# A change to a kernel

A Trainium2 kernel in Tile. Each change is traced through the code before it is run; then its result is given, and at the end why.

## The inputs

From the reference program:

~~~python
D_MODEL = 1024
BATCH = 1
SEQ = 512
DEPTH = 2
N_A_LAYERS = DEPTH // 2
N_B_LAYERS = DEPTH - N_A_LAYERS
CHUNK = 128
A_WIDTH = D_MODEL
A_GROUPS = 8
A_GROUP_DIM = A_WIDTH // A_GROUPS
HEAD_DIM = 64
N_Q_HEADS = D_MODEL // HEAD_DIM
N_KV_HEADS = 4
GQA_GROUP = N_Q_HEADS // N_KV_HEADS
WINDOW = 128
BLOCK = 128
D_FF = 2816
CONV_WIDTH = 3
PLE_DIM = 256
EPS = 1e-6
kernel_name = "yoco_gmlp_swa_sink_hybrid"
_drawn_inputs = setup_inputs
def setup_inputs(seed: int = 0) -> dict:
    key = jax.random.key(seed)
    ks = jax.random.split(key, 26)
    f32 = jnp.float32
    def nrm(k, shape, scale):
        return jax.random.normal(k, shape, f32) * scale
    def gain(k, shape):
        return 1.0 + 0.02 * jax.random.normal(k, shape, f32)
    d = D_MODEL
    return {
        "x": nrm(ks[0], (BATCH, SEQ, d), 1.0),
        "p": nrm(ks[1], (DEPTH, BATCH, SEQ, PLE_DIM), 1.0),
        "norm_mix": gain(ks[2], (DEPTH, d)),
        "norm_ffn": gain(ks[3], (DEPTH, d)),
        "norm_ple": gain(ks[4], (DEPTH, d)),
        "norm_kv": gain(ks[5], (d,)),
        "norm_final": gain(ks[6], (d,)),
        "a_w_in": nrm(ks[7], (N_A_LAYERS, d, 2 * A_WIDTH), d ** -0.5),
        "a_norm_v": gain(ks[8], (N_A_LAYERS, A_WIDTH)),
        "a_w_s": nrm(ks[9], (N_A_LAYERS, A_GROUPS, CHUNK, CHUNK), CHUNK ** -0.5),
        "a_b_s": 1.0 + nrm(ks[10], (N_A_LAYERS, A_GROUPS, CHUNK), 0.02),
        "a_w_out": nrm(ks[11], (N_A_LAYERS, A_WIDTH, d), A_WIDTH ** -0.5),
        "w_kv": nrm(ks[12], (d, 2 * N_KV_HEADS * HEAD_DIM), d ** -0.5),
        "b_w_q": nrm(ks[13], (N_B_LAYERS, d, N_Q_HEADS * HEAD_DIM), d ** -0.5),
        "b_sinks": nrm(ks[14], (N_B_LAYERS, N_Q_HEADS), 0.5),
        "b_w_o": nrm(ks[15], (N_B_LAYERS, N_Q_HEADS * HEAD_DIM, d), (N_Q_HEADS * HEAD_DIM) ** -0.5),
        "f_w_up": nrm(ks[16], (DEPTH, d, 2 * D_FF), d ** -0.5),
        "f_conv_w": nrm(ks[17], (DEPTH, CONV_WIDTH, 2 * D_FF), CONV_WIDTH ** -0.5),
        "f_conv_b": nrm(ks[18], (DEPTH, 2 * D_FF), 0.01),
        "f_w_down": nrm(ks[19], (DEPTH, D_FF, d), D_FF ** -0.5),
        "ple_w_in": nrm(ks[20], (DEPTH, PLE_DIM, d), PLE_DIM ** -0.5),
        "ple_w_gate": nrm(ks[21], (DEPTH, d, d), d ** -0.5),
        "ple_b_gate": nrm(ks[22], (DEPTH, d), 0.01),
    }
def setup_inputs(seed=0):
    import zlib
    import numpy as np
    out = dict(_drawn_inputs(seed))
    spreads = {}
    factors = {'norm_mix': 3.428,
     'norm_ffn': 3.746,
     'norm_ple': 64.0,
     'norm_kv': 8.0,
     'norm_final': 7.486,
     'a_norm_v': 7.98,
     'a_b_s': 5.419,
     'b_sinks': 22.768,
     'f_conv_b': 7.294,
     'ple_b_gate': 64.0}
    for name, (base, spread) in spreads.items():
        noise = np.random.default_rng([zlib.crc32(name.encode()), seed]).standard_normal(out[name].shape)
        drawn = base * np.exp(spread * noise) if base else spread * noise
        out[name] = __import__('jax').numpy.asarray(drawn.astype(out[name].dtype))
    for name, factor in factors.items():
        out[name] = (out[name] * factor).astype(out[name].dtype)
    return out
~~~

## The kernel

This version passes the check below. Parts that the changes do not touch are left out, as marked.

~~~python
from contextlib import ExitStack
import concourse.bass as bass
import concourse.tile as tile
from concourse import mybir
from concourse._compat import with_exitstack
from concourse.masks import make_identity
F32 = mybir.dt.float32
F32R = mybir.dt.float32r
AF = mybir.ActivationFunctionType
ALU = mybir.AluOpType
P = 128
D = 1024
S = 512
KD = D // P
NC = S // P
FF = 2816
NJ = FF // P
PARTS = [(0, 8), (8, 15), (15, 22)]
SLOTS = 9
N = S // 2
HEADS = 16
HD = 64
GROUPS = 4
GQ = HEADS // GROUPS
EPS = 1e-6
FAR = 1e37
VEC = {}
# ... lines 28 to 35 left out
NVEC = _at
UNIT = 1024
WBUFS = 4
FIRST = [(0, 0, 1), (1, 0, 1), (0, 1, 2), (1, 1, 2), (0, 2, 4), (0, 4, 8), (1, 2, 4), (1, 4, 8)]
IDLE = 9
@with_exitstack
def tile_yoco(ctx: ExitStack, tc: tile.TileContext, t, out: bass.AP, out_b: bass.AP):
    nc = tc.nc
    const = ctx.enter_context(tc.tile_pool(name="const", bufs=1))
    hp = ctx.enter_context(tc.tile_pool(name="hp", bufs=1))
    xp = ctx.enter_context(tc.tile_pool(name="xp", bufs=1))
    ap = ctx.enter_context(tc.tile_pool(name="arena", bufs=1))
    wp = ctx.enter_context(tc.tile_pool(name="wp", bufs=1))
    mp = ctx.enter_context(tc.tile_pool(name="mp", bufs=1))
    tp = ctx.enter_context(tc.tile_pool(name="tp", bufs=2))
    mmp = ctx.enter_context(tc.tile_pool(name="mmp", bufs=8, space=bass.MemoryType.PSUM))
    def psum(name):
        return mmp.tile([P, S], F32, tag="mm", name=name)
    pieces, paired = [], set()
    def plan(ap_, n, cols, own=None):
        if own and len(own) > 1:
            m = n // len(own)
            cuts = [(q * m, m) for q in range(len(own))]
        else:
            m = n if n <= UNIT else (n // cols + 1) // 2 * cols
            cuts = [(0, m), (m, n - m)] if m < n else [(0, n)]
        pieces.append((ap_, n, cuts, own))
    def plan_cols(w, n_chunks, kk, cols=256, k0=0):
        for c in range(n_chunks):
            plan(w[c, :, k0 * cols : (k0 + kk) * cols], kk * cols, cols)
    def plan_pair(w, k0, k1, own=None):
        paired.add(len(pieces))
        plan(w[:, :, k0 * 256 : k1 * 256].rearrange("c p m -> p c m"), (k1 - k0) * S, S, own)
    def plan_ffn(l):
        for i, (j0, j1) in enumerate(PARTS):
            if i == 0:
                plan_cols(t["w_up"][l], j1, KD)
            else:
                plan_cols(t["w_up"][l, j0 + 1 : j1], j1 - j0 - 1, KD)
            if i + 1 < len(PARTS):
                plan_cols(t["w_up"][l, j1 : j1 + 1], 1, KD)
            else:
                plan(t["pT"][l], 2 * S, S, own=[(mp, "m4", "m5")])
                plan_cols(t["w_pin"][l], 2, 4)
            plan_cols(t["w_down"][l], 4, j1 - j0, k0=j0)
    for q, k0, k1 in FIRST:
        plan_pair(t["w_v"][2 * q : 2 * q + 2], k0, k1)
    plan_cols(t["w_u"], 4, KD)
    plan_cols(t["w_out"], 4, KD)
    plan_ffn(0)
    plan_cols(t["w_gate"][0], 4, KD)
    plan_cols(t["w_kv"][0:1], 1, KD)
    plan_cols(t["w_q"][0:1], 1, KD)
    plan_cols(t["w_kv"][1:2], 1, KD)
    plan_cols(t["w_q"][1:4], 3, KD)
    plan_cols(t["w_o"], 4, KD)
    plan_ffn(1)
    free = [j % SLOTS for j in range(NJ, NJ + 8)]
    for c in range(2):
        for k0 in (0, 4):
            plan_pair(t["w_gate"][1, 2 * c : 2 * c + 2], k0, k0 + 4,
                      [(ap, f"ah{q}", f"al{q}") for q in free[k0 : k0 + 4]] if c else None)
    units = [(i, q, lo, n) for i, p in enumerate(pieces) for q, (lo, n) in enumerate(p[2])]
    raws, ready = {}, {}
    state = {"raw": 0, "unit": 0, "next": 0, "tags": [0, 1, 2], "turn": 0, "pt": 0}
    def load(upto, queue=nc.sync):
        while state["raw"] < min(upto, len(pieces)):
            j = state["raw"]
            a, m = pieces[j][:2]
            tags = state["tags"]
            r = wp.tile([P, 2 * UNIT], F32, tag=f"r{tags[state['turn'] % len(tags)]}", bufs=1, name=f"wraw{j}")
            state["turn"] += 1
            queue.dma_start(r[:, :m].rearrange("p (c m) -> p c m", c=2) if j in paired else r[:, :m], a)
            raws[j] = r
            state["raw"] += 1
    def pump(upto):
        while state["unit"] < min(upto, len(units)):
            i, q, lo, n = units[state["unit"]]
            load(i + 1)
            u = state["unit"]
            own = pieces[i][3]
            if own:
                pool, *tags = own[q]
                wh, wl = (pool.tile([P, n], F32R, tag=tg, name=f"own{u}_{tg}") for tg in tags)
            else:
                wh = wp.tile([P, UNIT], F32R, tag="wh", bufs=WBUFS, name=f"wh{u}")
                wl = wp.tile([P, UNIT], F32R, tag="wl", bufs=WBUFS, name=f"wl{u}")
            if i in paired:
                whole = raws[i][:, : pieces[i][1]].rearrange("p (c k n) -> p k c n", c=2, n=256)
                src = whole[:, lo // S : (lo + n) // S]
                hi, low = (x[:, :n].rearrange("p (k c n) -> p k c n", c=2, n=256) for x in (wh, wl))
            else:
                src, hi, low = raws[i][:, lo : lo + n], wh[:, :n], wl[:, :n]
            if u == 0:
                nc.vector.tensor_copy(hi, src)
            else:
                nc.scalar.copy(hi, src)
            nc.vector.tensor_sub(low, src, hi.bitcast(F32))
            ready[u] = (wh, wl, n)
            state["unit"] += 1
    def take():
        u = state["next"]
        pump(u + 1)
        state["next"] += 1
        return ready.pop(u)
    def chunk(cols, kk, ahead=WBUFS):
        pump(state["next"] + ahead)
        parts = []
        while len(parts) < kk:
            wh, wl, n = take()
            parts += [(wh, wl, j * cols) for j in range(n // cols)]
        assert len(parts) == kk
        return parts
    def mm3(ps, parts, xs, c0, n=P, first=True, last=True):
        for k, ((wh, wl, off), (xh, xl)) in enumerate(zip(parts, xs)):
            a, b = off + c0, off + c0 + n
            st = first and k == 0
            en = last and k == len(parts) - 1
            nc.tensor.matmul(ps, wh[:, a:b], xh, start=st, stop=False)
            nc.tensor.matmul(ps, wh[:, a:b], xl, start=False, stop=False)
            nc.tensor.matmul(ps, wl[:, a:b], xh, start=False, stop=en)
    def mm3t(ps, xs, parts, c0, n, tok, first=True, last=True):
        for k, ((wh, wl, off), (xh, xl)) in enumerate(zip(parts, xs)):
            a, b = off + c0, off + c0 + n
            s = slice(tok * P, (tok + 1) * P)
            st = first and k == 0
            en = last and k == len(parts) - 1
            nc.tensor.matmul(ps, xh[:, s], wh[:, a:b], start=st, stop=False)
            nc.tensor.matmul(ps, xl[:, s], wh[:, a:b], start=False, stop=False)
            nc.tensor.matmul(ps, xh[:, s], wl[:, a:b], start=False, stop=en)
    vec = const.tile([P, NVEC], F32, name="vec")
    def v(name, i):
        c = VEC[name] + i
        return vec[:, c : c + 1]
    h = [hp.tile([P, S], F32, tag=f"h{k}", name=f"h{k}") for k in range(KD)]
    nc.sync.dma_start(vec[:, :KD], t["vec"][:, :KD])
    load(1, nc.scalar)
    for c in range(2):
        nc.sync.dma_start(h[0][:, c * N : (c + 1) * N], t["xT"][0][:, c * N : (c + 1) * N])
    load(2)
    nc.sync.dma_start(h[1], t["xT"][1])
    load(3)
    nc.sync.dma_start(h[2], t["xT"][2])
    nc.sync.dma_start(h[3], t["xT"][3])
    load(4)
    for k in range(4, KD):
        nc.sync.dma_start(h[k], t["xT"][k])
        if k == 5:
            load(5)
    nc.sync.dma_start(vec[:, KD:], t["vec"][:, KD:])
    idle = tp.tile([P, P], F32R, tag="sq", name="idle")
    nc.vector.memset(idle.bitcast(F32), 1.0)
    one = const.tile([P, 1], F32, name="one")
    nc.vector.memset(one, 1.0)
    ones = const.tile([P, P], F32R, name="ones")
    nc.vector.tensor_copy(ones, one.to_broadcast([P, P]))
    nc.scalar.activation(const.tile([P, 1], F32, name="warm"), one, AF.Copy, scale=one)
    ps = psum("idle").rearrange("p (a b) -> p a b", a=4)
# ... lines 194 to 196 left out
    mean = const.tile([P, 1], F32, name="mean")
    nc.vector.memset(mean, 1.0 / D)
    minus_half = const.tile([P, NC], F32, name="minus_half")
    nc.vector.memset(minus_half, -0.5)
    ident = const.tile([P, P], F32, name="ident")
    make_identity(nc, ident)
    alike = const.tile([P, 4, 32], F32, name="alike")
    for q in range(4):
        s = slice(32 * q, 32 * (q + 1))
        nc.vector.tensor_scalar_mul(alike[s], ident[s, s].rearrange("p (o t) -> p o t", o=1).to_broadcast([32, 4, 32]),
                                    1.0 / D)
    def split_scaled(src, g, hi, lo):
        nc.scalar.activation(hi, src, AF.Copy, scale=g)
        nc.vector.scalar_tensor_tensor(lo, src, g, hi.bitcast(F32), op0=ALU.mult, op1=ALU.subtract)
    def split(src, hi, lo):
        nc.scalar.copy(hi, src)
        nc.vector.tensor_sub(lo, src, hi.bitcast(F32))
    def xtiles(pool, pre, tags):
        res = []
        for k in range(KD):
            hi = pool.tile([P, S], F32R, tag=f"{tags}h{k}", name=f"{pre}h{k}")
            lo = pool.tile([P, S], F32R, tag=f"{tags}l{k}", name=f"{pre}l{k}")
            res.append((hi, lo))
        return res
    class Norm:
        def __init__(self, name, gains):
            self.name = name
            self.xs = [(xtiles(pool, f"{name}{i}", tags), g) for i, (pool, tags, g) in enumerate(gains)]
            self.acc = self.quarter = None
        def split(self, k, i):
            xs, g = self.xs[i]
            split_scaled(h[k], g(k), *xs[k])
        def square(self, k, eng=None):
            sq = tp.tile([P, S], F32, tag="sq", name=f"{self.name}sq{k}")
            nc.scalar.activation(sq, h[k], AF.Square)
            if self.acc is None:
                self.acc = sq
            else:
                acc = tp.tile([P, S], F32, tag="acc", name=f"{self.name}acc{k}")
                (eng or nc.gpsimd).tensor_add(acc, self.acc, sq)
                self.acc = acc
        def take(self, k):
            self.split(k, 0)
            self.square(k, nc.vector if k == KD - 1 else None)
        def turn(self):
            sq = tp.tile([P, S], F32, tag="sq", name=f"{self.name}turn")
            nc.vector.transpose(sq, self.acc)
            self.quarter = const.tile([P, S // 32], F32, tag="quarter", bufs=1, name=f"{self.name}quarter")
            nc.vector.tensor_reduce(self.quarter, sq.rearrange("p (b f) -> p b f", f=32),
                                    axis=mybir.AxisListType.X, op=ALU.add)
        def begin(self):
            if self.quarter is None:
                self.turn()
            ps = psum(f"{self.name}ms")[:, : S // 32]
            nc.tensor.matmul(ps, alike.rearrange("p a b -> p (a b)"), self.quarter, start=True, stop=True)
            ms = ps.rearrange("p (c r) -> p r c", r=4)
            self.rt = inv_root([(slice(32 * r, 32 * (r + 1)), ms[32 * r : 32 * (r + 1), r, :]) for r in range(4)],
                               self.name, n=NC)
            return self.rt
        def rstd(self):
            r = tp.tile([P, S], F32, tag="rstd", name=f"{self.name}rstd")
            nc.scalar.copy(r, spread(self.rt, NC, self.name))
            return r
    def inv_root(ms, name, scale=1.0, n=None):
        if n is None:
            n = ms.shape[1]
            ms = [(slice(None), ms)]
        m = const.tile([P, n], F32, tag=f"ms{n}", bufs=2, name=f"{name}m")
        for some, x in ms:
            nc.vector.tensor_scalar(m[some, :], x, scale, EPS, op0=ALU.mult, op1=ALU.add)
        r = const.tile([P, n], F32, tag=f"rt{n}", bufs=2, name=f"{name}rt")
        nc.gpsimd.tensor_tensor(r, m, minus_half[:, :n], op=ALU.pow)
        return r
    def spread(r, n, name):
        dh = tp.tile([P, n, P], F32R, tag="acc", name=f"{name}dh")
        dl = tp.tile([P, n, P], F32R, tag="acc", name=f"{name}dl")
        ps = psum(f"{name}sp")[:, : n * P]
        rh = const.tile([P, n], F32R, tag=f"rh{n}", bufs=1, name=f"{name}rh")
        nc.vector.tensor_copy(rh, r)
        rl = const.tile([P, n], F32, tag=f"rl{n}", bufs=1, name=f"{name}rl")
# ... lines 277 to 280 left out
        for d, st, en in ((dh, True, False), (dl, False, True)):
            nc.tensor.matmul(ps, ones, d.rearrange("p a b -> p (a b)"), start=st, stop=en)
        return ps
    def slope(hd):
        return 2.0 ** (-8.0 * (hd + 1) / HEADS)
    def gain(name, l=0):
        return lambda k: v(name, l * KD + k)
    def dense_add(xs, kk, norm):
        for c in range(4):
            parts = chunk(256, kk)
            for j in range(2):
                m = 2 * c + j
                ps = psum(f"d{m}")
                mm3(ps, parts, xs, j * P)
                nc.vector.tensor_add(h[m], h[m], ps)
                if norm is not None:
                    norm.take(m)
    def ffn(l, norm, nxt):
        xs = norm.xs[0][0]
        rstds = []
        def up(j):
# ... lines 302 to 309 left out
            for s, ps in enumerate(pss):
                hs = tp.tile([P, S], F32, tag="hs", name=f"hs{j}_{s}")
# ... lines 312 to 314 left out
                c = tp.tile([P, S], F32, tag=f"c{s}", name=f"c{j}_{s}")
# ... lines 316 to 319 left out
            a = tp.tile([P, S], F32, tag="sg", name=f"a{j}")
            nc.scalar.activation(a, cs[0], AF.Silu)
            nc.vector.tensor_mul(a, a, cs[1])
            hi = ap.tile([P, S], F32R, tag=f"ah{j % SLOTS}", name=f"ah{j}")
            lo = ap.tile([P, S], F32R, tag=f"al{j % SLOTS}", name=f"al{j}")
            split(a, hi, lo)
            return hi, lo
        act = [up(0)]
        pe = None
        for i, (j0, j1) in enumerate(PARTS):
            act += [up(j) for j in range(j0 + 1, j1)]
            last = j1 == NJ
            if last:
                pe = ple_in_both() if l else ple_in(l)
            nact = [] if last else [up(j1)]
            dense_add(act, j1 - j0, nxt if last else None)
            act = nact
        return pe
    def ple_in(l):
        pw = chunk(S, 2)
        px = [(a[:, o : o + S], b[:, o : o + S]) for a, b, o in pw]
        pe = []
        for c in range(2):
            parts = chunk(256, 4)
            for q in range(2):
                pq = mp.tile([P, 2, S], F32, tag=f"m{2 * c + q}", name=f"pe{c}_{q}")
                for j in range(2):
                    ps = psum(f"pin{c}_{q}_{j}")
                    mm3(ps, parts[2 * q : 2 * q + 2], px, j * P)
                    nc.scalar.copy(pq[:, j, :], ps)
                    pe.append(pq[:, j, :])
        return pe
    def ple_in_both():
# ... lines 353 to 356 left out
        for c in range(2):
            parts = chunk(256, 4)
            pf = mp.tile([P, 4, N], F32, tag=f"m{c}", name=f"pef{c}")
# ... lines 360 to 365 left out
            for i in range(2):
                if c == 0:
                    tok.append(mp.tile([P, D], F32, tag=f"m{2 + i}", name=f"pet{i}"))
# ... lines 369 to 376 left out
    def ple(l, norm, nxt, pe):
        xs = norm.xs[0][0]
        rstd, held = None, []
        for c in range(4):
            parts = chunk(256, KD)
            for j in range(2):
# ... lines 383 to 387 left out
                if c or j:
                    for m, ps in held:
                        z = tp.tile([P, S], F32, tag="hs", name=f"z{m}")
                        nc.vector.tensor_mul(z, ps, rstd)
                        sg = tp.tile([P, S], F32, tag="sg", name=f"gs{m}")
# ... lines 393 to 399 left out
    zv = [mp.tile([P, D], F32, tag=f"m{c}", name=f"zv{c}") for c in range(NC)]
    vps = [[psum(f"v{q}_{c}") for c in range(NC)] for q in range(2)]
    def rows_in(k):
        if k:
            n0.split(k, 0)
        else:
            for c in range(2):
                s = slice(c * N, (c + 1) * N)
                split_scaled(h[0][:, s], v("norm_mix", 0), *(x[:, s] for x in xs[0]))
# ... lines 409 to 433 left out
    near = const.tile([P, P], F32, name="near")
    nc.gpsimd.iota(near, pattern=[[1, P]], base=0, channel_multiplier=-1, allow_small_or_imprecise_dtypes=True)
    back = const.tile([P, P], F32, name="back")
    nc.gpsimd.memset(back, -1.0 * P)
    nc.gpsimd.affine_select(out=back, in_=back, pattern=[[1, P]], compare_op=ALU.is_ge,
                            fill=0.0, base=-1, channel_multiplier=-1)
    far = const.tile([P, P], F32, name="far")
    nc.gpsimd.tensor_add(far, near, back)
    nc.gpsimd.affine_select(out=near, in_=near, pattern=[[-1, P]], compare_op=ALU.is_ge,
                            fill=-FAR, base=0, channel_multiplier=1)
    own = const.tile([P, P], F32, name="own")
    nc.gpsimd.memset(own, 1.0)
    nc.gpsimd.affine_select(out=own, in_=own, pattern=[[-1, P]], compare_op=ALU.is_ge,
                            fill=0.0, base=0, channel_multiplier=1)
    qscale = const.tile([P, KD], F32, name="qscale")
    for hd in range(HEADS):
        nc.gpsimd.memset(qscale[hd % 2 * HD : (hd % 2 + 1) * HD, hd // 2 : hd // 2 + 1], 1.0 / (8.0 * slope(hd)))
    wsT = mp.tile([P, 8, P], F32, tag="m4", name="wsT")
    nc.sync.dma_start(wsT, t["wsT"])
    bS = mp.tile([P, 8, P], F32, tag="m5", name="bS")
    nc.sync.dma_start(bS.rearrange("p a b -> p (a b)"), t["b_s"].partition_broadcast(P))
    sink = const.tile([P, HEADS], F32, name="sink")
    nc.sync.dma_start(sink, t["sinks"].partition_broadcast(P))
    nsink = const.tile([P, HEADS], F32, name="nsink")
    nc.gpsimd.tensor_scalar_mul(nsink, sink, -1.0)
    nc.gpsimd.affine_select(out=wsT, in_=wsT, pattern=[[0, 8], [1, P]], compare_op=ALU.is_ge,
                            fill=0.0, base=0, channel_multiplier=-1)
    ssv = const.tile([P, NC, 2], F32, name="ssv")
    for q in range(2):
        for c in range(NC):
            z = zv[c][:, q * S : (q + 1) * S]
            nc.scalar.activation(z, vps[q][c], AF.Gelu_apprx_tanh, scale=rt[:, c : c + 1])
            sq = tp.tile([P, S], F32, tag="sq", name=f"vsq{q}_{c}")
# ... lines 467 to 469 left out
    sv = const.tile([P, NC], F32, name="sv")
    nc.vector.tensor_reduce(sv, ssv, axis=mybir.AxisListType.X, op=ALU.add)
    rv = inv_root(sv, "v", 1.0 / D)
    for c in range(NC):
        nc.vector.tensor_scalar_mul(zv[c], zv[c], rv[:, c : c + 1])
    us = []
    for c in range(4):
# ... lines 477 to 480 left out
        for j in range(2):
            m = 2 * c + j
            ps = ups[j]
            z = tp.tile([P, S], F32, tag="hs", name=f"uz{m}")
            nc.vector.tensor_mul(z, ps, rstd)
            u = tp.tile([P, S], F32, tag="sg", name=f"u{m}")
# ... lines 487 to 491 left out
            s = tp.tile([P, S], F32, tag="c0", name=f"s{m}")
# ... lines 493 to 496 left out
            hi = ap.tile([P, S], F32R, tag=f"ah{m}", name=f"ush{m}")
            lo = ap.tile([P, S], F32R, tag=f"al{m}", name=f"usl{m}")
            split(u, hi, lo)
            us.append((hi, lo))
    nf = Norm("nf0", [(xp, "x", gain("norm_ffn", 0))])
    dense_add(us, KD, nf)
    dram = ctx.enter_context(tc.tile_pool(name="dram", bufs=1, space=bass.MemoryType.DRAM))
    lines = dram.tile([KD, 2, P], F32, name="lines")
    turned = const.tile([KD, 2, P], F32, name="turned")
    ps = psum("turned")
# ... lines 507 to 509 left out
    nc.vector.tensor_copy(turned, ps[:KD, : 2 * P].rearrange("m (i p) -> m i p", i=2))
    nc.sync.dma_start(lines, turned)
    npl = Norm("np0", [(xp, "x", gain("norm_ple", 0))])
    pe = ffn(0, nf, npl)
# ... lines 514 to 516 left out
    at = ctx.enter_context(tc.tile_pool(name="at", bufs=1))
    kh = [mp.tile([P, 2, S], F32R, tag=f"m{j}", name=f"kh{j}") for j in range(2)]
    kl = [mp.tile([P, 2, S], F32R, tag=f"m{2 + j}", name=f"kl{j}") for j in range(2)]
    sides = [slice(0, HD), slice(HD, P)]
    parts = chunk(256, KD)
    kps = [psum(f"k{j}") for j in range(2)]
    for k0, k1 in ((0, 6), (6, KD)):
        for j in range(2):
            mm3(kps[j], parts[k0:k1], xkv[k0:k1], j * P, first=k0 == 0, last=k1 == KD)
    for k in range(KD):
        nm.split(k, 1)
        if k == 3:
            nm.turn()
    rt = nm.begin()
    state["tags"] = [0, 1]
    parts = chunk(256, KD)
    qps = [psum(f"q0_{j}") for j in range(2)]
# ... lines 534 to 536 left out
    for j in range(2):
        kf = tp.tile([P, S], F32, tag="acc", name=f"kf{j}")
        nc.vector.tensor_mul(kf, kps[j], rstd)
        for e in range(2):
            nc.scalar.copy(kh[j][sides[e], e, :], kf[sides[e], :])
            nc.sync.dma_start(kh[j][sides[1 - e], e, :].bitcast(F32), kh[j][sides[e], e, :].bitcast(F32))
        for e in range(2):
            nc.vector.tensor_sub(kl[j][sides[e], e, :], kf[sides[e], :], kh[j][sides[e], e, :].bitcast(F32))
            nc.sync.dma_start(kl[j][sides[1 - e], e, :].bitcast(F32), kl[j][sides[e], e, :].bitcast(F32))
    def queries(ps, g, j):
        qf = tp.tile([P, S], F32, tag="sq", name=f"qf{g}_{j}")
        m = 2 * g + j
        nc.vector.scalar_tensor_tensor(qf, ps, qscale[:, m : m + 1], rstd, op0=ALU.mult, op1=ALU.mult)
        res = [tp.tile([P, S], F32R, tag=("hs", "sg", "c0", "c1")[2 * j + e], name=f"q{g}_{j}_{e}")
               for e in range(2)]
        if g == 0:
            for e, q in enumerate(res):
                me, it = sides[e], sides[1 - e]
                nc.scalar.copy(q[me, :], qf[me, :])
                nc.vector.tensor_sub(q[it, :], qf[me, :], q[me, :].bitcast(F32))
            return res
        hi = tp.tile([P, S], F32, tag="acc", name=f"qhi{g}_{j}")
        nc.scalar.copy(hi.bitcast(F32R), qf)
        nc.vector.tensor_sub(qf.bitcast(F32R), qf, hi)
        for e, q in enumerate(res):
            me, it = sides[e], sides[1 - e]
            nc.sync.dma_start(q[me, :].bitcast(F32), hi[me, :])
            nc.sync.dma_start(q[it, :].bitcast(F32), qf[me, :])
        return res
    qs = {0: []}
    for j in range(2):
        qs[0] += queries(qps[j], 0, j)
    vt = wp.tile([P, NC, GROUPS, 2, HD], F32R, tag="r2", bufs=1, name="vt")
    nrt = const.tile([P, NC], F32, name="nrt")
    nc.vector.tensor_scalar_mul(nrt, rt, -1.0)
    prs = mp.tile([P, 2, GQ, P + 1], F32, tag="m4", name="prs")
    diffs, vdt = [], {}
    def differences():
        for g in range(GROUPS):
            pool, tag = (ap, f"ah{5 + g}") if g < GROUPS - 1 else (mp, "m5")
            diffs.append(pool.tile([P, NC - 1, 2, HD], F32R, tag=tag, name=f"diff{g}"))
        for g in range(GROUPS):
            for c in range(1, NC):
                dh, dl = (diffs[g][:, c - 1, x, :] for x in range(2))
                src = vdt[c][:, g * HD : (g + 1) * HD]
                nc.gpsimd.tensor_copy(dh, src)
                nc.gpsimd.tensor_sub(dl, src, dh.bitcast(F32))
    box = {}
    def values(c):
        if c == 0:
            box["v"] = chunk(256, KD)
        ps = psum(f"vv{c}")
# ... lines 589 to 594 left out
        if c:
            d = vdt[c] = tp.tile([P, 2 * P], F32, tag="rstd" if c == 3 else "acc", name=f"vd{c}")
# ... lines 597 to 600 left out
    def project(g, j, k0, k1):
        if j == 0 and k0 == 0:
            box["q"] = chunk(256, KD, ahead=2)
            qs[g] = []
        if k0 == 0:
            box["qp"] = psum(f"q{g}_{j}")
        mm3(box["qp"], box["q"][k0:k1], xq[k0:k1], j * P, first=k0 == 0, last=k1 == KD)
        if k1 == KD:
            qs[g] += queries(box["qp"], g, j)
    def merge(m, k0, k1):
        if m // 2 not in box:
            box[m // 2] = chunk(256, KD, ahead=2)
        if k0 == 0:
            box[f"o{m}"] = psum(f"o{m}")
        mm3(box[f"o{m}"], box[m // 2][k0:k1], o2[k0:k1], m % 2 * P, first=k0 == 0, last=k1 == KD)
        box[f"k{m}"] = k1
    def more():
        pump(state["unit"] + 1)
    beside = {
        -1: [(values, 0), (values, 1), (values, 2), (values, 3), (differences,)],
        0: [(project, 1, 0, 0, 8), (more,)],
        1: [(project, 1, 1, 0, 8), (more,)],
        2: [(project, 2, 0, 0, 4)],
        3: [(project, 2, 0, 4, 8), (more,)],
        4: [(project, 2, 1, 0, 4), (more,)],
        5: [(project, 2, 1, 4, 8)],
        6: [(project, 3, 0, 0, 4), (more,)],
        7: [(project, 3, 0, 4, 8), (more,)],
        8: [(project, 3, 1, 0, 4)],
        9: [(project, 3, 1, 4, 8)],
        10: [(merge, 0, 0, 3), (more,)],
        11: [(merge, 0, 3, 4), (merge, 1, 0, 2), (more,)],
        12: [(merge, 1, 2, 4), (merge, 2, 0, 1)],
        13: [(merge, 2, 1, 4)],
        14: [(merge, 0, 4, 6), (merge, 1, 4, 6)],
        15: [(merge, 2, 4, 6)],
        16: [(merge, 3, 0, 6)],
        17: [(merge, 4, 0, 6)],
    }
    def fill(i):
        for f, *args in beside.get(i, []):
            f(*args)
    o2 = [[ap.tile([P, S], F32R, tag=f"a{x}{m}", name=f"o{x}{m}") for x in "hl"] for m in range(KD)]
    steps = [(g, n) for g in range(GROUPS) for n in range(NC)]
    live = {}
    def both(x):
        return x.rearrange("p (o k) -> p o k", o=1).to_broadcast([P, 2, P])
    def scores(i):
        g, n = steps[i]
        nk = 2 * P if n else P
        t0 = (n - 1) * P if n else 0
        pr = prs[:, i % 2]
        nc.gpsimd.tensor_copy(pr[:, :, P], nsink[:, GQ * g : GQ * (g + 1)])
        neg = at.tile([P, GQ], F32, tag="neg", bufs=2, name=f"neg{i}")
        for b in range(2):
            sc = psum(f"sc{i}_{b}").rearrange("p (e h k) -> p e h k", e=2, h=2)
            for j in range(2):
                o = sc[:, j].rearrange("p h k -> p (h k)")[:, :nk]
                q = qs[g][2 * b + j][:, n * P : (n + 1) * P]
                nc.tensor.matmul(o, q, kh[g // 2][:, g % 2, t0 : t0 + nk], start=True, stop=False)
                nc.tensor.matmul(o, q, kl[g // 2][:, g % 2, t0 : t0 + nk], start=False, stop=True)
            if n:
                nc.vector.copy_predicated(sc[:, :, 0, :], both(own.bitcast(mybir.dt.int32)), sc[:, :, 1, :])
            for j in range(2):
                e = 2 * b + j
                hd = GQ * g + e
                nc.vector.tensor_tensor_reduce(out=pr[:, e, :P], in0=far if n else near, in1=sc[:, j, 0, :],
                                               scale=-slope(hd), scalar=nsink[:, hd : hd + 1],
                                               op0=ALU.add, op1=ALU.min, accum_out=neg[:, e : e + 1])
        sm = at.tile([P, GQ], F32, tag="sm", bufs=2, name=f"sm{i}")
        for e in range(GQ):
            nc.scalar.activation(pr[:, e, :], pr[:, e, :], AF.Exp, bias=neg[:, e : e + 1], scale=-1.0,
                                 accum_out=sm[:, e : e + 1])
        live[i] = (pr, sm)
    def weights(i):
        pr, sm = live[i]
        ds = at.tile([P, GQ], F32, tag="ds", bufs=2, name=f"ds{i}")
        nc.vector.reciprocal(ds, sm)
        a = pr[:, :, :P]
        nc.vector.tensor_mul(a, a, ds.rearrange("p (e o) -> p e o", o=1).to_broadcast([P, GQ, P]))
        live[i] = pr
    def pair(name):
        q = state["pt"] = (state["pt"] + 1) % 3
        if q == 2:
            return [ap.tile([P, S], F32R, tag=f"a{x}{SLOTS - 1}", name=f"{name}{x}") for x in "hl"]
        return [pts4[:, 2 * q, :], pts4[:, 2 * q + 1, :]]
    def turn(i):
        g, n = steps[i]
        pr = live[i]
        tr = psum(f"tr{i}")
        for e in range(GQ):
            nc.tensor.transpose(tr[:, e * P : (e + 1) * P], pr[:, e, :P], ident)
        ph, pl = pair(f"p{i}")
        split(tr, ph, pl)
        live[i] = [(ph, pl)]
        if n:
            uh, ul = pair(f"u{i}")
            w = "p (e t) -> p e t"
            for u, p_ in ((uh, ph), (ul, pl)):
                nc.gpsimd.affine_select(out=u.rearrange(w, e=GQ), in_=p_.rearrange(w, e=GQ).bitcast(F32),
                                        pattern=[[0, GQ], [-1, P]], compare_op=ALU.is_ge, fill=0.0, base=-1,
                                        channel_multiplier=1)
            live[i].append((uh, ul))
    def mix(i):
        g, n = steps[i]
        pts = live.pop(i)
        ps = psum(f"pv{i}")
        todo = []
        for b, halves in enumerate(pts):
            both_halves = (diffs[g][:, n - 1] if b else vt[:, n, g]).rearrange("p a d -> p (a d)")
            todo += [(both_halves, x) for x in halves]
        for j, (lhs, rhs) in enumerate(todo):
            nc.tensor.matmul(ps, lhs, rhs, start=j == 0, stop=j == len(todo) - 1)
        o = side[:, 2 * S + i % 2 * N : 2 * S + (i % 2 + 1) * N].rearrange("p (b t) -> p b t", b=2)
        two = [side[sides[0], x * S : (x + 1) * S] for x in range(2)]
        for x in range(2):
            nc.scalar.copy(two[x], ps[sides[x], :])
        a, low = (x.rearrange("p (b e t) -> p e b t", b=2, e=2) for x in two)
        for e in range(2):
            nc.gpsimd.tensor_add(o[sides[e]], a[:, e], low[:, e])
        cols = slice(n * P, (n + 1) * P)
        for b in range(2):
            oh, ol = o2[2 * g + b]
            nc.scalar.copy(oh[:, cols], o[:, b, :])
            (nc.vector if i == last - 1 else nc.gpsimd).tensor_sub(ol[:, cols], o[:, b, :], oh[:, cols].bitcast(F32))
    last = len(steps)
    side = at.tile([P, 4 * S], F32, tag="vtl", name="side")
    fill(-1)
    state["tags"] = [0]
    pts4 = wp.tile([P, 4, S], F32R, tag="r1", bufs=1, name="pts4")
    for i in range(last + 2):
        if i < last:
            with tc.high_priority():
                scores(i)
        if i <= last:
            fill(i)
        if i >= 2:
            mix(i - 2)
        if i > last:
            fill(i)
        if 0 <= i - 1 < last:
            with tc.high_priority():
                turn(i - 1)
        if i < last:
            with tc.high_priority():
                weights(i)
    state["tags"] = [0, 1, 2]
    nf = Norm("nf1", [(xp, "x", gain("norm_ffn", 1))])
    for c in range(4):
        for m in (2 * c, 2 * c + 1):
            merge(m, box.get(f"k{m}", 0), KD)
            nc.vector.tensor_add(h[m], h[m], box[f"o{m}"])
            nf.take(m)
    npl = Norm("np1", [(xp, "x", gain("norm_ple", 1))])
    pef, pet = ffn(1, nf, npl)
    xs = npl.xs[0][0]
    half = slice(0, N)
    first = [(a[:, half], b[:, half]) for a, b in xs]
    facc = {}
    def gated(m, ps):
        z = tp.tile([P, N], F32, tag="hs", name=f"z{m}")
        nc.vector.tensor_mul(z, ps, rstd[:, half])
        sg = tp.tile([P, N], F32, tag="sg", name=f"gs{m}")
# ... lines 764 to 767 left out
        sq = tp.tile([P, N], F32, tag="sq", name=f"fsq{m}")
# ... lines 769 to 771 left out
        else:
            a = tp.tile([P, N], F32, tag="c0", name=f"facc{m}")
            nc.gpsimd.tensor_add(a, facc[0], sq)
            facc[0] = a
    parts = chunk(S, KD)
    pss = [psum(f"gate{m}")[:, :N] for m in range(4)]
    for m in range(4):
        mm3(pss[m], parts[:6], first[:6], m * P, last=False)
    rt = npl.begin()
    for m in range(4):
        mm3(pss[m], parts[6:], first[6:], m * P, first=False)
    turned_h = at.tile([P, 4 * S], F32, tag="vtl", name="hT")
    hT = [[turned_h[:, (2 * i + q) * S : (2 * i + q + 1) * S] for q in range(2)] for i in range(2)]
    for i in range(2):
# ... lines 786 to 789 left out
        for q in range(2):
            ps = psum(f"ht{i}_{q}")
            for m in range(4):
                nc.tensor.transpose(ps[:, m * P : (m + 1) * P], h[4 * q + m][:, N + i * P : N + (i + 1) * P], ident)
            nc.scalar.copy(hT[i][q], ps)
    parts2 = chunk(S, KD, ahead=2 * WBUFS)
    for m in range(4):
        ps = psum(f"gate{4 + m}")[:, :N]
        mm3(ps, parts2, first, m * P)
        gated(4 + m, ps)
    y = wp.tile([P, KD, N], F32, tag="r0", bufs=1, name="y")
    for m in range(KD):
        nc.scalar.activation(y[:, m, :], h[m][:, half], AF.Copy, scale=v("norm_final", m))
    brow, grow = (mp.tile([P, D], F32, tag=tag, name=f"row_{tag}") for tag in ("m4", "m5"))
    for i, r in enumerate((brow, grow)):
        nc.sync.dma_start(r.rearrange("p (m q) -> p m q", m=KD), lines[:, i, :].partition_broadcast(P))
    rows, whole = (tp.tile([P, S], F32R, tag="c1", name=f"rows{i}") for i in range(2))
    whole_f = whole.bitcast(F32)
    nc.gpsimd.memset(rows.bitcast(F32), 0.0)
    nc.vector.reciprocal(whole_f[:, 3 * P :], rstd[:, 3 * P :])
    for n, a, at0, lows in ((P, whole_f[:, 3 * P :], 0, 64), (2 * P, brow[:, D - 2 * P :], P, 32)):
        cols = slice(at0, at0 + n)
        nc.scalar.copy(whole[:, cols], a)
        for q in (0, 32, 64):
            if q == lows:
                nc.vector.tensor_sub(rows[q : q + 1, cols], a[q : q + 1], whole_f[q : q + 1, cols])
            else:
                nc.scalar.copy(rows[q : q + 1, cols], a[q : q + 1])
    ssq = const.tile([P, 2, 4], F32, name="ssq")
    total = const.tile([P, 4], F32, name="total")
    rfin = const.tile([P, 2], F32, name="rfin")
    yt = [wp.tile([P, D], F32, tag=f"r{1 + i}", bufs=1, name=f"yt{i}") for i in range(2)]
    cuts = [[(0, 512), (512, 512)], [(0, 512), (512, 256), (768, 256)]]
    def gate_t(i, n):
        c0, w = cuts[i][n]
        ps = psum(f"gt{i}_{n}")[:, :w]
        end = i == 1 and n == len(cuts[i]) - 1
        if end:
            nc.tensor.matmul(ps, rows[:, :P], rows[:, P : 3 * P], start=True, stop=False)
        mm3t(ps, xs, parts2 if c0 >= S else parts, c0 % S, w, 2 + i, first=not end)
        return ps
    def gated_t(i, n, ps):
        c0, w = cuts[i][n]
        end = i == 1 and n == len(cuts[i]) - 1
        r = rt[:, 2 + i : 3 + i]
        sg = tp.tile([P, w], F32, tag="sg", name=f"st{i}_{n}")
        if end:
            nc.scalar.activation(sg, ps, AF.Sigmoid, scale=r)
        else:
            z = tp.tile([P, w], F32, tag="hs", name=f"zt{i}_{n}")
# ... lines 840 to 844 left out
        sq = tp.tile([P, w], F32, tag="sq", name=f"sqt{i}_{n}")
        if i == 0 or n == 0:
            nc.scalar.activation(sq, hm, AF.Square, accum_out=ssq[:, i, n : n + 1])
        else:
            if n == 1:
                nc.vector.tensor_scalar(total[:, :1], ssq[:, 1, :1], 1.0 / D, EPS, op0=ALU.mult, op1=ALU.add)
            nc.vector.tensor_tensor_reduce(out=sq, in0=hm, in1=hm, scale=1.0 / D, scalar=total[:, n - 1 : n],
                                           op0=ALU.mult, op1=ALU.add, accum_out=total[:, n : n + 1])
        (nc.vector if i else nc.gpsimd).tensor_mul(yt[i][:, c0 : c0 + w], hm, grow[:, c0 : c0 + w])
    def final_t(i):
        if i:
            r = rfin[:, :1]
            nc.gpsimd.tensor_tensor(r, total[:, 2:3], minus_half[:, :1], op=ALU.pow)
        else:
            nc.vector.tensor_reduce(total[:, 3:], ssq[:, 0, :2], axis=mybir.AxisListType.X, op=ALU.add)
            r = inv_root(total[:, 3:], "fin1", 1.0 / D)
        for c0, c1 in ((0, 384), (384, 640), (640, D)):
# ... lines 862 to 864 left out
            else:
                nc.scalar.activation(y, y, AF.Copy, scale=r)
            (nc.sync if c0 else nc.scalar).dma_start(out_b[i, :, c0:c1], y)
    def final_root():
        ps = psum("fms")
        for c in range(N // P):
            nc.tensor.matmul(ps[:, c : c + 1], facc[0][:, c * P : (c + 1) * P], mean, start=True, stop=True)
        return inv_root(ps[:, : N // P], "fin0")
    def final(root):
        r = spread(root, N // P, "fin0")
        for m in range(0, KD, 4):
            nc.vector.tensor_mul(y[:, m : m + 4, :], y[:, m : m + 4, :],
                                 r.rearrange("p (o t) -> p o t", o=1).to_broadcast([P, 4, N]))
            for q in (m, m + 2):
                nc.sync.dma_start(out[q : q + 2].rearrange("k p s -> p k s"), y[:, q : q + 2, :])
    gated_t(0, 0, gate_t(0, 0))
    root = final_root()
    ps = gate_t(0, 1)
# ... lines 883 to 888 left out
def _layout(inputs):
    import numpy as np
    a = {k: np.asarray(x) for k, x in inputs.items()}
    def rows(w):
        return w.reshape(w.shape[0] // P, P, w.shape[1]).transpose(1, 0, 2)
    def cols(w, n=256):
        r = rows(w)
        return r.reshape(P, r.shape[1], -1, n).transpose(2, 0, 1, 3).reshape(w.shape[1] // n, P, -1)
    def per_feature(x):
        return x.reshape(-1, P).T
# ... lines 899 to 924 left out
def kernel(**inputs):
# ... lines 926 to 930 left out
    for name, a in _layout(inputs).items():
        arrays[f"in_{name}"] = a
        args[name] = nc.dram_tensor(f"in_{name}", a.shape, mybir.dt.from_np(a.dtype), kind="ExternalInput").ap()
    out = nc.dram_tensor("out_0", (KD, P, S // 2), F32, kind="ExternalOutput").ap()
    out_b = nc.dram_tensor("out_1", (NC // 2, P, D), F32, kind="ExternalOutput").ap()
# ... lines 936 to 941 left out
~~~

## The check

Each version is built for the chip and then run in the instruction-level simulator with its race detector on. The run must end, and the outputs must be finite and agree with the reference within bounds. A version can fail by a data race, a semaphore race, a deadlock, NaN or inf, wrong values, a read of memory that it has not written, or a refusal by the build. The simulator fills memory that was never written with NaN and refuses most reads of bytes that still belong to an earlier tile. Tile gives a tile its slot at its first write; tiles of one tag take their slots in the order in which the code first writes them, while other ready work may be reordered; a deadlock over slots is found when the kernel is built.

## Change 1, to the kernel above

~~~diff
--- before.py
+++ after.py
@@ -97,7 +97,11 @@
                       [(ap, f"ah{q}", f"al{q}") for q in free[k0 : k0 + 4]] if c else None)
     units = [(i, q, lo, n) for i, p in enumerate(pieces) for q, (lo, n) in enumerate(p[2])]
     raws, ready = {}, {}
-    state = {"raw": 0, "unit": 0, "next": 0, "tags": [0, 1, 2], "turn": 0, "pt": 0}
+    state = {"raw": 0, "unit": 0, "next": 0, "tags": [0, 1, 2], "turn": 0, "pt": 0, "split": None}
+    def behind(ins, front):
+        tc.add_manual_dep(ins.ins, front.ins.name,
+                          mybir.DependencyInfo(mybir.DependencyClass.NoSync, mybir.DependencyReason.DATA),
+                          reason="order")
     def load(upto, queue=nc.sync):
         while state["raw"] < min(upto, len(pieces)):
             j = state["raw"]
@@ -209,8 +213,9 @@
         nc.scalar.activation(hi, src, AF.Copy, scale=g)
         nc.vector.scalar_tensor_tensor(lo, src, g, hi.bitcast(F32), op0=ALU.mult, op1=ALU.subtract)
     def split(src, hi, lo):
-        nc.scalar.copy(hi, src)
+        ins = nc.scalar.copy(hi, src)
         nc.vector.tensor_sub(lo, src, hi.bitcast(F32))
+        return ins
     def xtiles(pool, pre, tags):
         res = []
         for k in range(KD):
@@ -691,7 +696,7 @@
         for e in range(GQ):
             nc.tensor.transpose(tr[:, e * P : (e + 1) * P], pr[:, e, :P], ident)
         ph, pl = pair(f"p{i}")
-        split(tr, ph, pl)
+        state["split"] = split(tr, ph, pl)
         live[i] = [(ph, pl)]
         if n:
             uh, ul = pair(f"u{i}")
@@ -711,19 +716,27 @@
             todo += [(both_halves, x) for x in halves]
         for j, (lhs, rhs) in enumerate(todo):
             nc.tensor.matmul(ps, lhs, rhs, start=j == 0, stop=j == len(todo) - 1)
+        low = side[sides[0], i % 2 * S : (i % 2 + 1) * S]
+        nc.scalar.copy(low, ps[sides[1], :])
         o = side[:, 2 * S + i % 2 * N : 2 * S + (i % 2 + 1) * N].rearrange("p (b t) -> p b t", b=2)
-        two = [side[sides[0], x * S : (x + 1) * S] for x in range(2)]
-        for x in range(2):
-            nc.scalar.copy(two[x], ps[sides[x], :])
-        a, low = (x.rearrange("p (b e t) -> p e b t", b=2, e=2) for x in two)
-        for e in range(2):
-            nc.gpsimd.tensor_add(o[sides[e]], a[:, e], low[:, e])
+        a, low = (x.rearrange("p (b e t) -> p e b t", b=2, e=2) for x in (ps[sides[0], :], low))
+        own_a = side[sides[0], 3 * S + i % 2 * N : 3 * S + (i % 2 + 1) * N].rearrange("p (b t) -> p b t", b=2)
+        nc.scalar.copy(own_a, a[:, 0])
+        nc.vector.tensor_add(o[sides[1]], a[:, 1], low[:, 1])
+        nc.gpsimd.tensor_add(o[sides[0]], own_a, low[:, 0])
+        live[i] = o
+    def finish(i):
+        g, n = steps[i]
+        o = live.pop(i)
         cols = slice(n * P, (n + 1) * P)
         for b in range(2):
             oh, ol = o2[2 * g + b]
-            nc.scalar.copy(oh[:, cols], o[:, b, :])
+            ins = nc.scalar.copy(oh[:, cols], o[:, b, :])
+            if i + 3 < LATE:
+                behind(ins, state["split"])
             (nc.vector if i == last - 1 else nc.gpsimd).tensor_sub(ol[:, cols], o[:, b, :], oh[:, cols].bitcast(F32))
     last = len(steps)
+    LATE = last - 2
     side = at.tile([P, 4 * S], F32, tag="vtl", name="side")
     fill(-1)
     state["tags"] = [0]
@@ -732,15 +745,21 @@
         if i < last:
             with tc.high_priority():
                 scores(i)
+        if LATE <= i < last + 1:
+            finish(i - 3)
         if i <= last:
             fill(i)
         if i >= 2:
             mix(i - 2)
+        if i - 2 >= last - 2:
+            finish(i - 2)
         if i > last:
             fill(i)
         if 0 <= i - 1 < last:
             with tc.high_priority():
                 turn(i - 1)
+        if 3 <= i < LATE:
+            finish(i - 3)
         if i < last:
             with tc.high_priority():
                 weights(i)
~~~

### Trace

1. The diff, hunk by hunk.
 - `state` gains `"split"`; `behind` adds a NoSync edge between two instructions.
 - `split` returns its ScalarE copy.
 - `turn` stores that copy in `state["split"]`.
 - `mix`: one ScalarE copy goes to `low` (two slots in `side`), a new `own_a` region appears, one add moves to VectorE with a PSUM operand, and `live[i] = o`. The writes of `o2` move into `finish(i)`, whose copies take the edge while `i + 3 < LATE`. `LATE = last - 2`.
 - Main loop: three call sites of `finish`. The `beside` table is untouched.

2. `side` columns. It is [128, 2048] with S = 512, N = 256. `low` takes partitions 0..63, columns 0..511 or 512..1023. `o` takes 1024..1279 or 1280..1535 on all partitions. `own_a` takes `3 * S + i % 2 * N`: 1536..1791 or 1792..2047 on partitions 0..63. Do any overlap? No: the ranges are disjoint and end at 2048, the tile's width. No pool grows.

3. Operands. `a` is `ps[sides[0], :]` rearranged to [64, 2, 2, 128], and `a[:, 0]` is [64, 2, 128], matching `own_a`. The tuple fed to the generator is built before `low` is rebound, so its second element is the [64, 512] copy. `nc.vector.tensor_add(o[sides[1]], a[:, 1], low[:, 1])` has one PSUM input and one SBUF input; the Trainium skill allows VectorE at most one tensor input from PSUM, so this is legal. GpSimd's remaining add reads `own_a` and `low[:, 0]`, both SBUF, so no GpSimd operand lies in PSUM. `own_a` and `low` are written by ScalarE ahead of their readers in program order, and Tile makes the waits.

4. Which steps does `finish` serve? `last` is 16 and `LATE` is 14.
 - `if 3 <= i < LATE: finish(i - 3)` gives trips 3..13, steps 0..10.
 - `if LATE <= i < last + 1: finish(i - 3)` gives trips 14, 15, 16, steps 11, 12, 13.
 - `if i - 2 >= last - 2: finish(i - 2)` gives trips 16, 17, steps 14, 15.
 Each step 0..15 is finished once. `live[i]` goes from the pair list to `o` in `mix`, then is popped in `finish`; the first `finish(0)` at trip 3 follows `mix(0)` at trip 2. No missing key.

5. Is an `o` slot overwritten before it is consumed? Step 0 uses slot 0: `mix(0)` at trip 2, `finish(0)` at trip 3, `mix(2)` at trip 4. In the middle, `mix(7)` at trip 9, `finish(7)` at trip 10, `mix(9)` at trip 11. At the end, `finish(12)` at trip 15 precedes `mix(14)` at trip 16, and `finish(13)` at trip 16 precedes `mix(15)` at trip 17. Every reuse comes after its reader in the code, so Tile's write-after-read tracking covers it.

6. The manual edge. At trip 3, `turn(2)` runs just before `finish(0)`, so `state["split"]` is a real instruction. It is set at trips 1 and 2 as well, never None at the first use. `i + 3 < LATE` holds for steps 0..10, exactly those called after `turn`. Both ends are ScalarE copies, the front one traced earlier, and the edge orders one queue without a semaphore. Does the front copy wait on the later one? It reads `tr` and writes the `pair` tiles, none of which need this `finish`, so no cycle shows here.

7. The moved writes of `o2`: who reads them, and when? Outside `finish`, the readers are `merge` calls, from `fill` and after the main loop, with `mm3(..., o2[k0:k1], ...)`; `mm3` passes `xh` and `xl` whole, all 512 columns. Tile `o2[2 * g + b]` is filled 128 columns per step, `cols = slice(n * P, (n + 1) * P)`, so group g is complete only after step 4g+3.
 - Group 0 (`o2[0]`, `o2[1]`) needs step 3: `finish(3)` at trip 6, well before trip 10.
 - Group 1 (`o2[2]`, `o2[3]`) needs step 7.
 - Group 2 (`o2[4]`, `o2[5]`) needs step 11.
 - Group 3 needs step 15.

8. Do the reads at trip 10 find group 1 complete? `beside[10]` has `(merge, 0, 0, 3)`, which reads `o2[0:3]`, that is `o2[2]` too. Before the change, `mix(7)` at trip 9 wrote `o2[2][:, 384:512]`, just in time for `fill(10)`. Now trip 10 runs `scores(10)`, then `fill(10)`, then `mix(8)`, `turn(9)`, and only then `finish(7)`, since 10 < 14 puts it at the third call site. So the matmuls for k = 2 are traced before the copy and subtraction that write columns 384..511 of `o2[2]` high and low. Through trip 9 only `finish(6)` has run, so columns 0..383 are written.

9. Could Tile move the write ahead of the read? Tile derives dependencies from traced order; here the read precedes the write, so the pair becomes write-after-read, and the write is held behind the matmul. `with tc.high_priority()` does not wrap `finish`, and it could not reverse a dependency in any case. No other line writes those columns of `o2[2]`.

10. What lies there? `o2[2]` has tags `ah2` and `al2`, whose slot it took at its first write in `finish(4)`, trip 7. The last printed earlier holder of those tags is activation j = 20 of the first `ffn`, since 20 % 9 = 2. The bytes of columns 384..511 therefore still belong to that earlier tile when `merge(0, 0, 3)` reads them. The simulator refuses such a read.

11. The other merges. Trip 11 `(merge, 0, 3, 4)` and `(merge, 1, 0, 2)` follow `finish(7)`. Trip 12 and 13 read at most `o2[3]`. Trip 14 `(merge, 0, 4, 6)` needs step 11, and `finish(11)` stands before `fill(14)`. Trips 15 to 17 read up to `o2[5]`, complete. The final merges follow `finish(15)`. Only trip 10 is out of order.

12. Weighing. Layout, legality, slot reuse and the ordering edge close. The fault at trip 10 is fixed by program order and holds on every schedule: PE reads the last 128 columns of `o2[2]` before they are written. The forecast is a refused read of another tile's bytes; wrong values would be the consequence only if the read were let through.

Verdict before the run: it reads memory that it has not written, or goes out of bounds (chance of passing: 4 in 100).

### Result

The version read memory that it had not written, or went out of bounds.

~~~text
RuntimeError: Attempt to read data for sbuf tensor oh2_4466 (id: 740) accessed memory that's potentially conflicting with
  - n10h2_3865 (line 222, id: 614)
~~~

## Trying a fix

Steps 8 and 10 hold the fault: `oh2_4466` (id 740) is the high tile of `o2[2]`, read unfinished by `merge(0, 0, 3)`. The bytes belong to `n10h2_3865` (line 222, id 614), a norm tile from `xtiles`, likely on `ah2` through left-out lines, rather than activation 20.

~~~diff
--- before.py
+++ after.py
@@ -634,6 +634,6 @@
         8: [(project, 3, 1, 0, 4)],
         9: [(project, 3, 1, 4, 8)],
-        10: [(merge, 0, 0, 3), (more,)],
-        11: [(merge, 0, 3, 4), (merge, 1, 0, 2), (more,)],
+        10: [(merge, 0, 0, 2), (more,)],
+        11: [(merge, 0, 2, 4), (merge, 1, 0, 2), (more,)],
         12: [(merge, 1, 2, 4), (merge, 2, 0, 1)],
         13: [(merge, 2, 1, 4)],
~~~

Trip 10 now reads only `o2[0:2]`, complete since `finish(3)`; k = 2 moves to trip 11, after `finish(7)`. Output 0 keeps its accumulation order, flags, PSUM tile and `chunk` call, so no space is added. Later merges already follow their writers. The remaining risk is a slot deadlock or race around the deferred copies and the manual edge, but every such dependency points backwards in traced order. Chance of passing: 92 in 100.

The patched version passed the check.

The run confirms that this patch removes the refusal and shows no second fault; the patched version was not run on a chip. The patch cures the fault and keeps all of change 1. It gives up the three matmuls of k = 2 in trip 10, which move to trip 11. Calling `finish(7)` ahead of `fill(10)` would be another place to mend. The line that gives `n10h2` its tag is left out; the message shows that its bytes conflict with those of `oh2`, whose tag is `ah2`.

## Why change 1 failed

The code traces `merge(0, 0, 3)` before `finish(7)` in trip 10. Tile derives its dependencies from the traced order, so a read traced before a write of the same bytes stays before it. The message adds that bytes of another tile are refused.

Before change 1, `mix(7)` in trip 9 wrote these columns ahead of `fill(10)`. A chip (not run) would be harmed by the faulty order: stale values go into output chunk 0 for tokens 384 to 511, and that partial product is never repeated.

The trace in hindsight. The forecast of the trace was right, and by the right cause. Step 8 decided it, and step 9 closed the escape by reordering.

Step 10 is false on the holder: "The bytes of columns 384..511 therefore still belong to that earlier tile" meant activation j = 20, but the message names a norm tile. 20 % 9 = 2 is right, yet a later tile, likely made in left-out lines, held the bytes.

The patched version keeps the manual edge and passed, which fits step 6.

To carry over. When a change moves the writes of a tile later in the code, find for each reader the last write of the bytes it reads, and check that this write is still traced before the read. In a loop with a schedule table, count both the trip and the place within the trip.
